# A change to a kernel

A Trainium2 kernel in Tile. Each change is traced through the code before it is run; then its result is given, and at the end why.

## The inputs

From the reference program:

~~~python
D_MODEL = 1024
BATCH = 1
SEQ = 256
DEPTH = 4
GRID_W = 64
CTX_LEN = 256
N_MIXERS = 3
D_FF = 4 * D_MODEL
RMS_EPS = 1e-6
ROPE_BASE = 10000.0
Q_BLOCK = 128
FOURIER_GROUPS = 4
DIFF_HEADS = D_MODEL // 128
DIFF_HEAD_DIM = D_MODEL // (2 * DIFF_HEADS)
DIFF_V_DIM = 2 * DIFF_HEAD_DIM
MLA_HEADS = 16
MLA_NOPE_DIM = 64
MLA_ROPE_DIM = 32
MLA_V_DIM = 64
MLA_Q_RANK = 256
MLA_KV_RANK = 128
MLA_DOWN = MLA_Q_RANK + MLA_KV_RANK + MLA_ROPE_DIM
N_FOURIER = (DEPTH + 2) // 3
N_DIFF = (DEPTH + 1) // 3
N_MLA = DEPTH // 3
DEPTH_2 = 2
N_META = 16
BLOCK = 128
EPS = 1e-6
D_INNER = 2 * D_MODEL
SSD_HEAD_DIM = 64
SSD_HEADS = D_INNER // SSD_HEAD_DIM
SSD_GROUPS = 8
SSD_HEADS_PER_GROUP = SSD_HEADS // SSD_GROUPS
SSD_STATE = 128
CONV_WIDTH = 4
CONV_DIM = D_INNER + 2 * SSD_GROUPS * SSD_STATE
ATTN_HEAD_DIM = 64
ATTN_Q_HEADS = D_MODEL // ATTN_HEAD_DIM
ATTN_KV_HEADS = ATTN_Q_HEADS // 4
ATTN_REP = ATTN_Q_HEADS // ATTN_KV_HEADS
D_ATTN = ATTN_Q_HEADS * ATTN_HEAD_DIM
def setup_inputs(seed=0):
    out = dict(first_inputs(seed))
    for name, value in second_inputs(seed + 1).items():
        if name != "x":
            out[name + "_2"] = value
    return out
def setup_inputs(seed=0):
    import zlib
    import numpy as np
    out = dict(_drawn_inputs(seed))
    spreads = {}
    factors = {'fourier_b': 4.533,
     'diff_lambda_q1': 8.0,
     'diff_subln_g': 4.603,
     'mla_q_norm_g': 8.0,
     'mla_kv_norm_g': 8.0,
     'norm1_g_2': 2.787,
     'b_gate_2': 8.0,
     'conv_b_2': 6.111,
     'd_skip_2': 30.722,
     'ssd_norm_g_2': 4.14,
     'q_norm_g_2': 8.0,
     'k_norm_g_2': 8.0,
     'sinks_2': 8.0}
    for name, (base, spread) in spreads.items():
        noise = np.random.default_rng([zlib.crc32(name.encode()), seed]).standard_normal(out[name].shape)
        drawn = base * np.exp(spread * noise) if base else spread * noise
        out[name] = jnp.asarray(drawn.astype(out[name].dtype))
    for name, factor in factors.items():
        out[name] = (out[name] * factor).astype(out[name].dtype)
    return out
~~~

## The kernel

This version passes the check below. Parts that the changes do not touch are left out, as marked.

~~~python
import math
from contextlib import ExitStack
from types import SimpleNamespace
import numpy as np
import concourse.bass as bass
import concourse.tile as tile
from concourse import mybir
F32 = mybir.dt.float32
F32R = mybir.dt.float32r
I32 = mybir.dt.int32
AF = mybir.ActivationFunctionType
ALU = mybir.AluOpType
AX = mybir.AxisListType
P = 128
# ... lines 15 to 17 left out
NL = 256
# ... lines 19 to 105 left out
def prep(inp):
    f = {k: np.asarray(v) for k, v in inp.items()}
    o = dict(_constants())
    o["xtok"] = np.concatenate([f["x"][0], f["ctx"][0]], axis=0).reshape(4, P, 2, 512).transpose(0, 2, 1, 3)
# ... lines 110 to 130 left out
    wq, wk, wv = np.split(f["diff_w_qkv"][0], 3, axis=1)
    o["diff_w"] = np.concatenate(
        [_units(w, 8, 256)[:, 0] for w in (wk, wv, wq, f["diff_w_o"][0])])
    lam = np.stack([f["diff_lambda_q1"][0], f["diff_lambda_k1"][0],
                    f["diff_lambda_q2"][0], f["diff_lambda_k2"][0]])
    o["lam"] = np.ascontiguousarray(np.broadcast_to(lam.reshape(1, 256), (P, 256)))
    mv = [f["diff_subln_g"][0].reshape(P, 1), _vecT(f["mla_q_norm_g"][0]),
          _vecT(f["mla_kv_norm_g"][0])]
    o["mixv"] = np.ascontiguousarray(np.concatenate(mv, axis=1))
    wd = f["mla_w_down"][0]
    wd = np.concatenate([wd[:, :384]] + [wd[:, 384:416]] * 4, axis=1)
    o["mla_wd"] = _units(wd, 8, 256)[:, 0]
    wq = f["mla_w_uq"][0].reshape(256, 16, 96)
    wq = np.concatenate([wq[:, :, 64:].reshape(256, 512), wq[:, :, :64].reshape(256, 1024)], axis=1)
    o["mla_wuq"] = _units(wq, 2, 768)[:, 0]
    wkv = f["mla_w_ukv"][0].reshape(P, 16, 2, 64).transpose(0, 2, 1, 3).reshape(P, 2048)
    o["mla_wukv"] = np.ascontiguousarray(wkv)
    o["mla_wo"] = _units(f["mla_w_o"][0], 8, 256)[:, 0]
    pm = _rot_perm()
    qcols = np.empty((8, 2, 64), np.int64)
    for t in range(8):
        for h in range(2):
            qh = (2 * (t // 4) + h) * 4 + t % 4
            qcols[t, h] = qh * 64 + np.arange(64)
    arows = qcols.reshape(-1)
    qperm = qcols[:, :, pm].reshape(-1)
    kperm = (np.arange(4)[:, None] * 64 + pm[None, :]).reshape(-1)
    u, v2, dtw, wdn, wad, wo2, up, dn = [], [], [], [], [], [], [], []
    for l in range(DEPTH2):
        w = f["w_in_2"][l]
        z, xbc, dt, q, k, v, gt = np.split(w, [2048, 6144, 6176, 7200, 7456, 7712], axis=1)
        cols = []
        for g in range(8):
            cols += [xbc[:, 256 * g:256 * g + 256], xbc[:, 2048 + 128 * g:2176 + 128 * g],
                     xbc[:, 3072 + 128 * g:3200 + 128 * g], z[:, 256 * g:256 * g + 256]]
        big = np.concatenate(cols + [k[:, kperm], q[:, qperm], v, gt], axis=1)
        u.append(_units(big, 8, 256)[:, 0])
        dtw.append(_units(dt, 8, 32)[0, 0])
        wdn.append(_units(f["w_ssd_down_2"][l], 8, 256))
        wad.append(_units(f["w_attn_down_2"][l][arows], 8, 256)[:, 0])
        wo2.append(_units(f["w_o_2"][l], 8, 256)[:, 0])
        up.append(_units(f["w_mlp_up_2"][l], 8, 256)[:, 0])
        dn.append(_units(f["w_mlp_down_2"][l], 8, 256).swapaxes(0, 1))
        cw = f["conv_w_2"][l].reshape(4, 32, P).transpose(2, 1, 0).reshape(P, 128)
        cb = _vecT(f["conv_b_2"][l])
        dtb = np.broadcast_to(f["dt_bias_2"][l], (P, 32))
        al = np.broadcast_to(f["a_log_2"][l], (P, 32))
        dsk = _vecT(np.repeat(f["d_skip_2"][l], 64))
        sg = _vecT(f["ssd_norm_g_2"][l])
        qg = np.tile(f["q_norm_g_2"][l][pm], 2).reshape(P, 1)
        kg = np.tile(f["k_norm_g_2"][l][pm], 2).reshape(P, 1)
        bg = _vecT(f["b_gate_2"][l])
        sk = np.broadcast_to(f["sinks_2"][l][(qcols[:, :, 0] // 64).reshape(-1)], (P, 16))
        v2.append(np.concatenate([cw, cb, dtb, al, dsk, sg, qg, kg, bg, sk], axis=1))
    o["w_in"] = np.stack(u)
    o["w_dt"] = np.stack(dtw)
    o["w_sd"] = np.stack(wdn)
    o["w_ad"] = np.stack(wad)
    o["w_o2"] = np.stack(wo2)
    o["w_up"] = np.stack(up)
    o["w_dn"] = np.stack(dn)
    o["vec2"] = np.ascontiguousarray(np.stack(v2))
    o["metaT"] = np.ascontiguousarray(
        f["meta_tokens_2"].T.reshape(KT, P, NMETA).transpose(1, 0, 2)).reshape(P, KT * NMETA)
    mm = np.zeros((P, 16), np.float32)
    mm[:16] = o.pop("mmask")
    o["mmask"] = mm
    for name, parts in PACKS.items():
        o[name] = np.concatenate([o.pop(k) for k, _ in parts], axis=1)
    return {k: np.ascontiguousarray(v) for k, v in o.items()}
PACKS = {
    "k0": [("ident", 128), ("cT", 16), ("mod_b", 192), ("mixv", 4), ("gains", 120), ("metaT", 128)],
    "mixc": [("rope_d", 512), ("rope_m", 512), ("lam", 256)],
    "k2": [("tri", 144), ("stri", 128), ("hsel", 32), ("rot", 544), ("amask", 416), ("mmask", 16),
           ("last16", 1), ("rsel", 6), ("odd", 1)],
# ... lines 206 to 216 stand in the diff
V2 = dict(cw=0, cb=128, dtb=160, al=192, dsk=224, sg=240, qg=256, kg=257, bg=258, sk=274)
class Body:
    def __init__(self, ctx, tc, I, out, upto=None, dump=None):
        self.ctx, self.tc, self.nc, self.I, self.out = ctx, tc, tc.nc, I, out
        self.upto, self.dump = upto, dump
        self.n = 0
    def nm(self, s):
        self.n += 1
        return f"{s}_{self.n}"
    def pool(self, name, bufs=1, psum=False, ctx=None):
        kw = dict(space=bass.MemoryType.PSUM) if psum else {}
        return (ctx or self.ctx).enter_context(self.tc.tile_pool(name=name, bufs=bufs, **kw))
    def consts(self, name, pool, eng, late=False):
        parts = PACKS[name]
        t = pool.tile([P, sum(n for _, n in parts)], F32, name=name)
        d = eng.dma_start(t, self.I[name])
        if late:
            self.tc.keep_in_program_order(d)
        res, c = {}, 0
        for k, n in parts:
            res[k] = t[:, c:c + n]
            c += n
        return res
    def mm(self, cols=512):
        return self.ps.tile([P, 512], F32, tag="mm", name=self.nm("mm"))
    def aux(self):
        return self.pa.tile([P, 512], F32, tag="aux", name=self.nm("aux"))
    def sm(self, cols, tag=None):
        if tag:
            return self.sp.tile([P, 24], F32, tag=tag, name=self.nm(tag), bufs=2)[:, :cols]
        t = self.sp.tile([P, 16], F32, tag="sm", name=self.nm("sm"))
        return t[:, :cols]
    def g(self, dt=F32):
        return self.gp.tile([P, self.gcols], dt, tag="g", name=self.nm("g"))
    def raw(self, ap, cols):
        r = self.wr.tile([P, 2048], F32, tag="raw", name=self.nm("raw"))
        self.nc.sync.dma_start(r[:, :cols], ap)
        return r
    def loadw(self, ap, kt, c, by="c"):
        nc = self.nc
        n = kt * c
        r = self.raw(ap, n)[:, :n].rearrange("p (k c) -> p k c", c=c)
        halves = []
        for i in range(2):
            if by == "c":
                v, hk, hc = r[:, :, i * c // 2:(i + 1) * c // 2], kt, c // 2
            else:
                v, hk, hc = r[:, i * kt // 2:(i + 1) * kt // 2, :], kt // 2, c
            hi = self.wh.tile([P, 1024], F32R, tag="whi", name=self.nm("whi"))
            lo = self.wl.tile([P, 1024], F32R, tag="wlo", name=self.nm("wlo"))
            hi = hi[:, :hk * hc].rearrange("p (k c) -> p k c", c=hc)
            lo = lo[:, :hk * hc].rearrange("p (k c) -> p k c", c=hc)
            nc.scalar.copy(hi, v)
            nc.vector.tensor_tensor(out=lo, in0=v, in1=hi.bitcast(F32), op=ALU.subtract)
            halves.append((hi, lo))
        if by == "c":
            def get(part, k, c0, c1):
                i = c0 // (c // 2)
                return halves[i][part][:, k, c0 - i * c // 2:c1 - i * c // 2]
        else:
            def get(part, k, c0, c1):
                i = k // (kt // 2)
                return halves[i][part][:, k - i * kt // 2, c0:c1]
        return get
    def mm3(self, ps, w, c0, c1, xs, first=True, last=True):
        mm = self.nc.tensor.matmul
        n = len(xs)
        for k in range(n):
            mm(ps, w(0, k, c0, c1), xs[k][0], start=first and k == 0, stop=False)
            mm(ps, w(0, k, c0, c1), xs[k][1], start=False, stop=False)
        for k in range(n):
            mm(ps, w(1, k, c0, c1), xs[k][0], start=False, stop=last and k == n - 1)
    def linear(self, aps, xs, n, evac, m0=0):
        for u, ap in enumerate(aps):
            w = self.loadw(ap, 8, 256)
            for j in range(2):
                ps = self.mm()
                self.mm3(ps[:, :n], w, j * P, j * P + P, xs)
                evac(m0 + 2 * u + j, ps)
                yield
    def linear_k(self, aps, xs, n, evac, m0=0):
        mm = self.nc.tensor.matmul
        ns = n if isinstance(n, list) else [n] * 2 * len(aps)
        ws = [self.loadw(ap, 8, 256) for ap in aps]
        pss = [self.mm() for _ in range(2 * len(aps))]
        for k in range(8):
            for i, ps in enumerate(pss):
                w = ws[i // 2]
                c0 = (i % 2) * P
                n = ns[i]
                mm(ps[:, :n], w(0, k, c0, c0 + P), xs[k][0][:, :n], start=k == 0, stop=False)
                mm(ps[:, :n], w(0, k, c0, c0 + P), xs[k][1][:, :n], start=False, stop=False)
                mm(ps[:, :n], w(1, k, c0, c0 + P), xs[k][0][:, :n], start=False, stop=k == 7)
            if k < 7:
                yield
# ... lines 312 to 317 stand in the diff
        a, b, lag, q = self.pp
        due = 0.0
        for it in items:
            q.append((it, a(*it)))
            due += rate
            while due >= 1.0:
                next(fill, 0)
                due -= 1.0
            if len(q) > lag:
                it, r = q.pop(0)
                b(*it, r)
    def pipe_end(self, fill, rate):
        a, b, lag, q = self.pp
        while q:
            for _ in range(int(rate)):
                next(fill, 0)
            it, r = q.pop(0)
            b(*it, r)
    def pair(self, n):
        if 2 * n <= self.gcols:
            t = self.g(F32R)
            return t[:, :n], t[:, n:2 * n]
        return self.g(F32R)[:, :n], self.g(F32R)[:, :n]
    def split(self, src):
        nc = self.nc
        n = src.shape[-1]
        hi, lo = self.pair(n)
        nc.scalar.copy(hi, src)
        nc.vector.tensor_tensor(out=lo, in0=src, in1=hi.bitcast(F32), op=ALU.subtract)
        return hi, lo
    def rstd_of(self, ss, dst, scale, eps=None):
        nc = self.nc
        p, n = dst.shape
        wide = n > 32
        tt, ts, stt = nc.vector.tensor_tensor, nc.vector.tensor_scalar, nc.vector.scalar_tensor_tensor
        v, t = [self.tp.tile([P, 512 if wide else 32], F32, tag=w if wide else u, name=self.nm(u), bufs=2)[:p, :n]
                for u, w in (("rv", "t"), ("rt", "t2"))]
        with self.tc.high_priority(AHEAD):
            vs = v.rearrange("p (b j) -> p b j", j=ss.shape[2]) if len(ss.shape) == 3 else v
            if eps is None:
                ts(out=vs, in0=ss, scalar1=scale, scalar2=EPS, op0=ALU.mult, op1=ALU.add)
            else:
                stt(out=vs, in0=ss, scalar=scale, in1=eps, op0=ALU.mult, op1=ALU.add)
            ts(out=dst.bitcast(I32), in0=v.bitcast(I32), scalar1=-0.5, scalar2=float(0x5F3759DF),
               op0=ALU.mult, op1=ALU.add)
            for _ in range(3):
                tt(out=t, in0=dst, in1=dst, op=ALU.mult)
                stt(out=t, in0=t, scalar=-0.5, in1=v, op0=ALU.mult, op1=ALU.mult)
                stt(out=dst, in0=t, scalar=1.5, in1=dst, op0=ALU.add, op1=ALU.mult)
    def blocks(self, n):
        return (n + P - 1) // P
    def rows(self, cols):
        t = self.rp.tile([P, 32], F32, tag="r", name=self.nm("r"))
        return t[:, :cols]
    def colsum(self, ss, sqs, ones, n):
        for g in range(self.blocks(n)):
            c0 = min(g * P, n - P)
            for i, sq in enumerate(sqs):
                self.nc.tensor.matmul(ss[:, g], sq[:, c0:c0 + P], ones, start=i == 0, stop=i == len(sqs) - 1)
    def rowsum(self, ss, j, nj, sqs, sel, n):
        w = sel[:, 96 - 32 * j:224 - 32 * j]
        for i, sq in enumerate(sqs):
            self.nc.tensor.matmul(ss[:, :n], w, sq[:, :n], start=j == 0 and i == 0,
                                  stop=j == nj - 1 and i == len(sqs) - 1)
    def turn(self, ss, n, wins=None):
        rows = P
        wins = wins or [min(g * P, n - P) for g in range(self.blocks(n))]
        nb = len(wins)
        t = self.tp.tile([P, 272], F32, tag="rs", name=self.nm("rs"), bufs=1)
        self.nc.scalar.copy(t[:rows, :n], ss[:rows, :n])
        pt = self.aux()
        for g, c0 in enumerate(wins):
            self.nc.tensor.transpose(pt[:, rows * g:rows * g + rows], t[:rows, c0:c0 + P], self.ident[:rows, :rows])
        return pt[:, :rows * nb].rearrange("p (b r) -> p b r", r=rows)
    def row_roots(self, ss, n, scale):
# ... lines 393 to 424 left out
    def sumsq(self, xs, n):
        nc = self.nc
        acc = None
        for k, x in enumerate(xs):
# ... lines 429 to 465 left out
    def mod_b(self, uu, sb, dst):
        nc = self.nc
        pt = self.aux()
        for b in range(2):
            nc.tensor.transpose(pt[:, b * P:b * P + P], sb[:, b * P:b * P + P], self.ident)
        c0 = 2 * uu
        t2 = self.sm(4)
        nc.vector.tensor_reduce(
            out=t2.rearrange("p (b j) -> p b j", j=2),
            in_=pt[:, :256].rearrange("p (b g q) -> p b q g", g=4, q=32)[:, :, 0:2, :],
# ... lines 476 to 479 left out
    def mod_units(self, units, dst, where="r"):
        prev = None
        for i, uu in enumerate(units):
# ... lines 483 to 516 left out
    def norm_new(self, asc, mod, shc):
        nb = self.nb = SimpleNamespace(asc=asc, mod=mod, shc=shc, done=set(), bc={})
        nb.acc = self.tp.tile([P, 512], F32, tag="sqa", name=self.nm("sqa"), bufs=2)
        nb.hs = [self.pair(NF) for _ in range(KT)]
# ... lines 521 to 528 left out
    def norm_mod(self, s, k):
# ... lines 530 to 533 left out
        _, c0, c1 = BOTH[s]
# ... lines 535 to 560 left out
    def head(self, aps, evac, ns=(NF,) * 4):
        nb, mm = self.nb, self.nc.tensor.matmul
        ws = [self.loadw(ap, 8, 256) for ap in aps]
        pss = [self.mm() for _ in range(4)]
# ... lines 565 to 618 left out
    def pre_head(self, aps, evac, c0=0):
# ... lines 620 to 623 left out
        pss = [self.mm() for _ in range(4)]
# ... lines 625 to 662 left out
    def final_add(self, m):
        nc = self.nc
        if m == 0:
            self.fin = [self.tp.tile([P, 512], F32, tag="sqa", name=self.nm("sqa"), bufs=2) for _ in range(2)]
        x, xm, g = self.x[m][:, :NL], self.xt[m][:, :L2], self.gains[:, 64 + m:65 + m]
        for i, (v, acc) in enumerate(zip((x, xm), self.fin)):
# ... lines 669 to 677 left out
    def final_rstd(self):
# ... lines 679 to 681 left out
        for c, acc, c0 in [(i, self.fin[0], i * P) for i in range(2)] + [(2 + i, self.fin[1], w) for i, w in enumerate(wins)]:
# ... lines 683 to 743 left out
    def start(self, mod):
# ... lines 745 to 766 left out
        for s in range(2):
# ... lines 768 to 775 left out
            for tt in range(2):
                for h in range(2):
                    x = xk[2 * s + tt, h]
                    hi, lo = self.pair(512)
                    last = nc.scalar.activation(hi, x, AF.Copy, scale=r[:, tt:tt + 1])
# ... lines 781 to 810 left out
        with self.tc.issue_after(last.ins), self.tc.issue_after(mlast.ins):
# ... lines 812 to 839 left out
        for g in range(MIXG):
            for half in range(2):
                pq = [self.mm(), self.mm()]
                for i in range(2):
                    first = True
                    for kk in range(2):
# ... lines 846 to 848 left out
                        for n_, (a, b) in enumerate(((c2[i][0], uh), (c2[i][1], uh), (c2[i][0], ul))):
# ... lines 850 to 869 left out
        self.drain(self.mod_units([8, 9, 10, 11], mod, "rggr"))
# ... lines 871 to 874 left out
        for m, ps in enumerate(pss):
# ... lines 876 to 883 left out
        for _ in range(5):
            next(pend)
        self.nb.asc = self.norm_scale(0, 4, 4, mod)
        for _ in self.tail([I["fourier_w"][0, u] for u in (2, 3)], fs, ev, 4):
            next(pend, 0)
        self.drain(pend)
# ... lines 890 to 980 left out
    def transpose_p(self, p, pts, qi):
# ... lines 982 to 985 left out
        for i, pt in enumerate(pts):
            nc.scalar.copy(pt[:, :, qi * P:qi * P + P],
                           ps[:, 256 * i:256 * i + 256].rearrange("p (j q) -> p j q", q=P))
    def diff(self, mod, nxt):
        nc = self.nc
        I = self.I
        lam_init = 0.8 - 0.6 * math.exp(-0.3 * 1)
        self.mixc = self.consts("mixc", self.mixp, nc.sync, True)
        rope, lamv = self.mixc["rope_d"], self.mixc["lam"]
        cos, sin = rope[:, 0:256], rope[:, 256:512]
        pr = self.mixp.tile([P, 2, 64], F32, name="lampr")
        lv = lamv.rearrange("p (a b e) -> p a b e", a=2, b=2)
        nc.vector.tensor_tensor(out=pr, in0=lv[:, :, 0, :], in1=lv[:, :, 1, :], op=ALU.mult)
        l2 = self.mixp.tile([P, 2], F32, name="l2")
        nc.vector.tensor_reduce(out=l2, in_=pr, axis=AX.X, op=ALU.add)
        nc.scalar.activation(l2, l2, AF.Exp)
        nlam = self.mixp.tile([P, 1], F32, name="nlam")
        nc.vector.tensor_tensor(out=nlam, in0=l2[:, 1:2], in1=l2[:, 0:1], op=ALU.subtract)
        nc.vector.tensor_scalar(out=nlam, in0=nlam, scalar1=lam_init, scalar2=None, op0=ALU.subtract)
        sg = self.mixp.tile([P, 1], F32, name="sg")
        nc.vector.tensor_scalar(out=sg, in0=self.mixv[:, 0:1], scalar1=1 - lam_init, scalar2=None,
                                op0=ALU.mult)
        ks, qs, vs = {}, {}, {}
        def ev_rope(dst):
            def ev(m, ps):
                t = self.g()
                self.rope_tile(ps, t, cos, sin, 0, P, 256, SWAP16)
                nc.scalar.copy(t[:, 256:512], ps[:, 256:512])
                dst[m] = t
            return ev
        def kq(g):
            yield from self.linear([I["diff_w"][g]], hs, 512, ev_rope(ks), m0=2 * g)
            yield from self.linear([I["diff_w"][8 + g]], hs, 512, ev_rope(qs), m0=2 * g)
        def val(g):
            w = self.loadw(I["diff_w"][4 + g], 8, 256, by="k")
            for j2 in range(2):
                vs[g, j2] = self.g()[:, :512].rearrange("p (j e) -> p j e", e=256)
            for j in range(4):
                ps = self.mm()
                sl = slice(j * P, j * P + P)
                for k in range(8):
                    nc.tensor.matmul(ps[:, :256], hs[k][0][:, sl], w(0, k, 0, 256), start=k == 0, stop=False)
                    nc.tensor.matmul(ps[:, :256], hs[k][0][:, sl], w(1, k, 0, 256), start=False, stop=False)
                    nc.tensor.matmul(ps[:, :256], hs[k][1][:, sl], w(0, k, 0, 256), start=False, stop=k == 7)
                nc.scalar.copy(vs[g, j // 2][:, j % 2, :], ps[:, :256])
                yield
        scale = 64.0 ** -0.5
        os_, of, kx = {}, {}, {}
        dac, dss, dr = [self.mixp.tile([P, 32], F32, name=nm_) for nm_ in ("dac", "dss", "dr")]
        def keys(h):
            kx[h] = self.split(ks.pop(h)[:, :512])
        def scores(h, it):
            self.rows_add(RATES[1])
            nq, k0, nk = (1, 0, 512) if it < 2 else (2, 256, 256)
            if h == 0 and it == 0:
                keys(0)
            q = self.split(qs[h][:, it * P:(it + nq) * P])
            if it == 2 and h < 7:
                keys(h + 1)
            s = [self.aux(), self.aux()]
            for c in range(nq):
                for n_, (a, b) in enumerate(((0, 0), (0, 1), (1, 0))):
                    for i in range(2):
                        r = slice(64 * i, 64 * i + 64)
                        nc.tensor.matmul(s[i][:, c * nk:c * nk + nk], q[a][r, c * P:c * P + P],
                                         kx[h][b][r, k0:k0 + nk], start=n_ == 0, stop=n_ == 2)
            mx, nm, ac, r = [self.sm(4)[:, :2 * nq] for _ in range(4)]
            for i in range(2):
                nc.vector.tensor_reduce(out=mx[:, i * nq:i * nq + nq], in_=s[i].rearrange("p (c k) -> p c k", c=nq),
                                        axis=AX.X, op=ALU.max)
            nc.vector.tensor_scalar(out=nm, in0=mx, scalar1=-scale, scalar2=None, op0=ALU.mult)
            es = [self.g() for _ in range(2)]
            c0 = 4 * h + it
            for i in (1, 0):
                for c in range(nq):
                    nc.scalar.activation(es[i][:, c * nk:c * nk + nk], s[i][:, c * nk:c * nk + nk], AF.Exp,
                                         bias=nm[:, i * nq + c:i * nq + c + 1], scale=scale,
                                         accum_out=ac[:, c:c + 1] if i else dac[:, c0 + c:c0 + c + 1])
            nc.vector.reciprocal(r[:, :nq], ac[:, :nq])
            nc.vector.scalar_tensor_tensor(out=r[:, :nq], in0=r[:, :nq], scalar=nlam, in1=dac[:, c0:c0 + nq],
                                           op0=ALU.mult, op1=ALU.mult)
            for c in range(nq):
                sl = slice(c * nk, c * nk + nk)
# ... lines 1069 to 1082 stand in the diff
            nj = 4 // nq
            for j in range(4):
                jk = j if it < 2 else 2 + j % 2
                nc.tensor.matmul(o[:, j // nj * P:j // nj * P + P], pt[:, j * P:j * P + P],
                                 vs[g, jk // 2][:, jk % 2, e0:e0 + P], start=j % nj == 0, stop=j % nj == nj - 1)
            nc.scalar.copy(of[h][:, it * P:(it + nq) * P], o[:, :nq * P])
            sq = self.tp.tile([P, 512], F32, tag="sq", name=self.nm("sq"), bufs=2)
            for c in range(nq):
                nc.scalar.activation(sq[:, c * P:c * P + P], o[:, c * P:c * P + P], AF.Square,
                                     accum_out=dss[:, 4 * h + it + c:4 * h + it + c + 1])
            if it == 2:
                hc = slice(4 * h, 4 * h + 4)
                ep = self.sm(4)
                nc.vector.scalar_tensor_tensor(out=ep, in0=dac[:, hc], scalar=EPS, in1=dac[:, hc],
                                               op0=ALU.mult, op1=ALU.mult)
                self.rstd_of(dss[:, hc], dr[:, hc], 1.0 / P, ep)
                o3 = of[h].rearrange("p (q e) -> p q e", e=P)
                nc.vector.tensor_tensor(out=o3, in0=o3, in1=dr[:, hc].unsqueeze(2).to_broadcast([P, 4, P]), op=ALU.mult)
        def finish(h):
            ps = self.aux()
            o = of.pop(h)
            for j in range(4):
                nc.tensor.transpose(ps[:, j * P:j * P + P], o[:, j * P:j * P + P], self.ident)
            hi, lo = self.pair(512)
            nc.scalar.activation(hi, ps, AF.Copy, scale=sg)
            nc.vector.scalar_tensor_tensor(out=lo, in0=ps, scalar=sg, in1=hi.bitcast(F32), op0=ALU.mult,
                                           op1=ALU.subtract)
            os_[h] = (hi, lo)
        def ev_kq0(m, ps):
            ev_rope(ks if m < 2 else qs)(m % 2, ps)
        def qkv(g):
            yield from kq(g)
            yield from val(g)
        def out(m, ps, streams=BOTH):
            if m == 0:
                self.rows_to(12)
                nxt()
            self.resid(m, ps, streams, mod, 2)
            self.norm_add(m, streams[0][1], streams[-1][2])
        yield from self.head([I["diff_w"][0], I["diff_w"][8]], ev_kq0)
# ... lines 1123 to 1147 stand in the diff
        I = self.I
        rope = self.mixc["rope_m"]
        cos, sin = rope[:, 0:256], rope[:, 256:512]
        down = {}
        def ev(m, ps):
            if m == 3:
                t = self.g()
                self.rope_tile(ps, t, cos, sin, 0, P, 256, SWAP8)
                nc.scalar.copy(t[:, 256:512], ps[:, 256:512])
                down["kr"] = t
            else:
                n = NL if m < 2 else NF
                t = self.g()
                nc.scalar.copy(t[:, :n], ps[:, :n])
                sq = self.g()
                nc.scalar.activation(sq[:, :n], ps[:, :n], AF.Square)
                down[m] = (t, sq)
        yield from self.head([I["mla_wd"][0], I["mla_wd"][1]], ev, (NL, NL, NF, NF))
        def nrm(ms, scale, n):
            bc = self.rstd_bcast([down[m][1][:, :n] for m in ms], n, scale)
            res = []
            for m in ms:
                t = self.tp.tile([P, 512], F32, tag="t", name=self.nm("t"), bufs=2)
                nc.vector.scalar_tensor_tensor(out=t[:, :n], in0=down[m][0][:, :n],
                                               scalar=self.mixv[:, 1 + m:2 + m], in1=bc[:, :n],
                                               op0=ALU.mult, op1=ALU.mult)
                res.append(self.split(t[:, :n]))
            return res
        cqn = nrm([0, 1], 1.0 / 256, NL)
        wq = [self.loadw(I["mla_wuq"][0], 2, 768, by="k")]
        qr = []
        for t in range(4):
            ps = self.mm()
            self.mm3(ps[:, :NL], wq[0], t * P, t * P + P, cqn)
            r = self.g()
            self.rope_tile(ps, r, cos, sin, 0, P, NL, SWAP8)
            qr.append(r)
            yield
        kvn = nrm([2], 1.0 / 128, NF)
        wkv = self.loadw(I["mla_wukv"], 1, 2048)
        vs = {}
        for j in range(4):
            for hf in range(2):
                vs[j, hf] = self.g()
                for q2 in range(2):
                    ps = self.mm()
                    sl = slice(j * P, j * P + P)
                    c0 = 1024 + hf * 512 + q2 * 256
                    for a, b, st, sp in ((kvn[0][0], 0, True, False), (kvn[0][0], 1, False, False),
                                         (kvn[0][1], 0, False, True)):
                        nc.tensor.matmul(ps[:, :256], a[:, sl], wkv(b, 0, c0, c0 + 256), start=st, stop=sp)
                    nc.scalar.copy(vs[j, hf][:, q2 * 256:q2 * 256 + 256], ps[:, :256])
        yield
        scale = 96.0 ** -0.5
        os_ = {}
        qn, kn, pts, obank = {}, {}, {}, {}
        def keys(hp):
            ps = self.mm()
            self.mm3(ps, wkv, hp * P, hp * P + P, kvn)
            for i in range(2):
                t = self.g()
                nc.scalar.copy(t[0:64, :512], ps[64 * i:64 * i + 64, :])
                nc.vector.tensor_copy(t[64:96, :512], down["kr"][64:96, :512])
                kn[2 * hp + i] = t
        def queries(hp):
            ps = self.mm()
            if hp < 2:
                self.mm3(ps[:, :NL], wq[0], 512 + hp * P, 640 + hp * P, cqn)
            else:
                if hp == 2:
                    wq.append(self.loadw(I["mla_wuq"][1], 2, 768, by="k"))
                self.mm3(ps[:, :NL], wq[1], (hp - 2) * P, (hp - 1) * P, cqn)
            t = self.g()
            for i in range(2):
                h = 2 * hp + i
# ... lines 1223 to 1226 left out
        def scores(h, qi):
            self.rows_add(RATES[3])
            s = self.aux()
            nc.tensor.matmul(s, qn[h][:, qi * P:qi * P + P], kn[h][0:96, :512], start=True, stop=True)
            mx = self.sm(1)
            nc.vector.tensor_reduce(out=mx, in_=s, axis=AX.X, op=ALU.max)
            nm = self.sm(1)
            nc.vector.tensor_scalar(out=nm, in0=mx, scalar1=-scale, scalar2=None, op0=ALU.mult)
            p = self.g()
            ac = self.sm(1)
            nc.scalar.activation(p[:, :512], s, AF.Exp, bias=nm, scale=scale, accum_out=ac)
            r = self.sm(1)
            nc.vector.reciprocal(r, ac)
            nc.vector.tensor_scalar(out=p[:, :512], in0=p[:, :512], scalar1=r, scalar2=None, op0=ALU.mult)
            return p
        def values(h, qi, p):
            hp, i = h // 2, h % 2
            if qi == 0:
                pts[h] = [self.g()[:, :512].rearrange("p (j q) -> p j q", q=256) for _ in range(2)]
            self.transpose_p(p, pts[h], qi)
            if i == 1 and qi == 1:
                o = self.aux()
                for j in range(4):
                    for ii in range(2):
                        hf, e0 = (2 * hp + ii) // 8, ((2 * hp + ii) % 8) * 64
                        nc.tensor.matmul(o[64 * ii:64 * ii + 64, 0:256], vs[j, hf][:, e0:e0 + 64],
                                         pts[2 * hp + ii][j // 2][:, j % 2], start=j == 0, stop=j == 3)
                os_[hp] = self.split(o[:, :NL])
# ... lines 1255 to 1269 left out
        for _ in range(LEAD):
            next(pj)
        wo = self.linear_k([I["mla_wo"][0], I["mla_wo"][1]], os_, NL, out)
        for hp in range(8):
            items = [(h, qi) for h in (2 * hp, 2 * hp + 1) for qi in range(2)]
            fill = pj if hp < 7 else wo
            if hp == 0:
                self.pipe_begin(scores, values, 2)
            self.pipe_feed(items, fill, 0.5 if hp < 7 else 1)
            yield
        self.pipe_end(wo, 1)
        self.drain(wo)
        yield from self.linear([I["mla_wo"][u] for u in (2, 3)], [os_[h] for h in range(8)], NL, out, m0=4)
    def run(self, gen, rate, start=0, early=iter(())):
        for i, _ in enumerate(gen):
            if i >= 2:
                next(early, 0)
# ... lines 1287 to 1293 left out
    def rows_to(self, n):
        while self.rows_n < n:
            next(self.rows_gen, 0)
            self.rows_n += 1
    def chain(self, *gens):
        for g_ in gens:
            yield from g_
# ... lines 1301 to 1309 left out
    def drain(self, g):
        for _ in g:
            pass
# ... lines 1313 to 1334 left out
    def first(self):
        nc, I = self.nc, self.I
        with ExitStack() as ctx:
            self.x = [t[:, NMETA:] for t in self.xt]
            self.mixp = self.pool("mixp", ctx=ctx)
            self.gp = self.pool("gp", 41, ctx=ctx)
            self.gcols = 520
            mp = self.pool("modp", ctx=ctx)
# ... lines 1343 to 1356 left out
            self.rows_gen = self.chain(self.mod_rows(1, (2,) * 6, mods[1]),
# ... lines 1358 to 1360 left out
            for l in range(DEPTH):
# ... lines 1362 to 1383 left out
                elif l == 1:
                    self.drain(self.diff(mod, nxt_mlp))
                elif l == 2:
                    self.drain(self.mla(BOTH[:1], mod, nxt_mlp))
                    n, streams = NL, BOTH[:1]
                else:
                    self.drain(self.fourier(mod, nxt_mlp))
# ... lines 1391 to 1404 left out
                self.run(mlp, (RATES[0], RATES[2], RATES[4], 0)[l], START,
# ... lines 1406 to 1410 left out
    def dt_path(self, hs, l, v):
# ... lines 1412 to 1420 left out
        pt = self.aux()
        for j, c0 in enumerate(toks):
            nc.tensor.transpose(pt[:, 32 * j:32 * j + 32], raw[:, c0:c0 + P], self.ident[0:32, 0:32])
        tt, ts, stt = nc.vector.tensor_tensor, nc.vector.tensor_scalar, nc.vector.scalar_tensor_tensor
        y, e, z, z2, q = [self.g()[:, :96] for _ in range(5)]
        bias = v("dtb", 32)
        tt(out=y.rearrange("p (j h) -> p j h", h=32), in0=pt[:, 0:96].rearrange("p (j h) -> p j h", h=32),
# ... lines 1428 to 1482 left out
    def ssd_group(self, g, xs, B, C, zs, us):
# ... lines 1484 to 1487 left out
        o0, nq = self.o0, L2 - self.o0
        tt = nc.vector.tensor_tensor
        xdt = []
        for j, c0 in enumerate((0, 128, 144)):
            pt = self.aux()
            for i in range(2):
                nc.tensor.transpose(pt[:, i * P:i * P + P], xs[i][:, c0:c0 + P], self.ident)
            t = self.xd.tile([P, 256], F32, tag=f"xdt{j}", name=self.nm("xdt"))
            tt(out=t.rearrange("p (h e) -> p h e", e=64), in0=pt[:, :256].rearrange("p (h e) -> p h e", e=64),
# ... lines 1497 to 1569 left out
    def ssd_norm(self, half, us):
# ... lines 1571 to 1573 left out
        nq = L2 - self.o0
        for gg in range(4):
            bc = self.aux()
            b = nc.tensor.matmul(bc[:, :nq], self.rsel[:, gg:gg + 1].to_broadcast([P, P]), r, start=True, stop=True)
            self.tc.keep_in_program_order(b)
# ... lines 1579 to 1584 left out
    def qk_ev(self, v, dst):
# ... lines 1586 to 1588 left out
        def flush():
            for jj, t in enumerate(grp):
# ... lines 1591 to 1636 left out
    def attention(self, qt, kt, vT, qr, os_, fill, rate):
# ... lines 1638 to 1640 left out
        o0, nq = self.o0, L2 - self.o0
        va = {}
        for nm_, c0, cn in (("a", 16, 128), ("b", 144, 128), ("m", 0, 16)):
            pt = self.aux()
            for i in range(2):
                nc.tensor.transpose(pt[:, i * P:i * P + P], vT[i][:, c0:c0 + P], self.ident)
            t = self.vz if nm_ == "m" else self.sc.tile([cn, 256], F32, tag="v" + nm_, name=self.nm("v"))
            nc.scalar.copy(t[0:cn], pt[0:cn, 0:256])
            va[nm_] = t
        if not o0:
# ... lines 1651 to 1679 left out
            pt = self.aux()
            for t in range(16):
                nc.tensor.transpose(pt[0:16, 16 * t:16 * t + 16], s3[:, t], self.ident[0:16, 0:16])
            nc.scalar.copy(self.mz[0:16], pt[0:16, 0:256])
        yield
        def probs(t):
            sms, mx = [], self.sm(4)
            ss = [[self.aux(), self.aux()] for _ in range(2)]
            for b, cn in enumerate((144, 272)):
# ... lines 1689 to 1713 left out
            for i in range(2):
                for b, (c0, cn) in enumerate(((0, 144), (144, 272))):
# ... lines 1716 to 1722 left out
            for i in range(2):
                for b, (c0, cn) in enumerate(((0, 144), (144, 272))):
# ... lines 1725 to 1760 left out
        self.pipe_begin(probs, apply, 1)
        self.pipe_feed([(t,) for t in range(8)], fill, rate)
        self.pipe_end(fill, int(rate))
        yield
    def second(self):
        nc, I = self.nc, self.I
        n = L2
        with ExitStack() as ctx:
            kp = self.pool("k2", ctx=ctx)
# ... lines 1770 to 1797 left out
            self.gp = self.pool("g2", 54, ctx=ctx)
            self.gcols = L2
            self.xd = self.pool("xd", 2, ctx=ctx)
            self.sc = self.pool("sc", 1, ctx=ctx)
            for l in range(DEPTH2):
                self.vec = self.sc.tile([P, 290], F32, tag="vec", name=self.nm("vec"))
                nc.sync.dma_start(self.vec, I["vec2"][l])
                def v(nm_, cnt):
                    return self.vec[:, V2[nm_]:V2[nm_] + cnt]
# ... lines 1807 to 1843 left out
                for u in order[2:4]:
                    xs, nu, c0 = part(u, nb.xp, xq)
                    for _ in self.linear([W[u]], xs, nu, lambda m, ps, c0=c0: ev_g3(m, *self.pre_ev(ps, c0)), m0=2 * u):
                        for _ in range(2):
# ... lines 1848 to 1852 left out
                lg = self.chain(*(self.linear([W[u]], *part(u, hs, hq)[:2], ev_g3, m0=2 * u) for u in order[4:]))
                next(lg)
                dtp = self.dt_path(hs, l, v)
                next(dtp)
                for _ in range(NDT):
                    next(lg)
                self.drain(dtp)
# ... lines 1860 to 1876 left out
                fill = iter(())
                for g in range(8):
                    sg_ = self.ssd_group(g, (grp[g, 0], grp[g, 1]), grp[g, 2], grp[g, 3], (grp[g, 4], grp[g, 5]), us)
                    nl, nf = SCHED[g]
                    for i in range(4):
                        next(sg_, 0)
                        if (g, i) == (4, 2):
                            fill = sd(0, self.ssd_norm(0, us))
                        for _ in range((i + 1) * nl // 4 - i * nl // 4):
                            next(lg, 0)
                        for _ in range((i + 1) * nf // 4 - i * nf // 4):
                            next(fill, 0)
                    self.drain(sg_)
                    yield
                self.drain(fill)
# ... lines 1892 to 1898 left out
                def chain(*gens):
                    for g_ in gens:
                        yield from g_
                fill = chain(sd1, lgt)
                yield from self.attention([qk[2 + i] for i in range(8)], [qk[0], qk[1]], [qk[10], qk[11]],
                                          [qk["r", i] for i in range(2)], os_, fill, 2.7)
                self.drain(fill)
# ... lines 1906 to 1937 left out
    def build(self):
# ... lines 1939 to 1950 left out
        self.drain(self.second())
def kernel(**inputs):
# ... lines 1953 to 1956 left out
    I = {k: nc.dram_tensor(f"in_{k}", list(a.shape), F32, kind="ExternalInput").ap() for k, a in arrays.items()}
    out = nc.dram_tensor("out_0", [KT, P, NL], F32, kind="ExternalOutput").ap()
    with tile.TileContext(nc) as tc:
        with ExitStack() as ctx:
            Body(ctx, tc, I, out).build()
    r = run_bass_kernel_spmd(nc, [{f"in_{k}": a for k, a in arrays.items()}], core_ids=[0])
    y = r.results[0]["out_0"].reshape(D, NL)
    return np.ascontiguousarray(y.T).reshape(1, NL, D)
~~~

## The check

Each version is built for the chip and then run in the instruction-level simulator with its race detector on. The run must end, and the outputs must be finite and agree with the reference within bounds. A version can fail by a data race, a semaphore race, a deadlock, NaN or inf, wrong values, a read of memory that it has not written, or a refusal by the build. The simulator fills memory that was never written with NaN and refuses most reads of bytes that still belong to an earlier tile. Tile gives a tile its slot at its first write; tiles of one tag take their slots in the order in which the code first writes them, while other ready work may be reordered; a deadlock over slots is found when the kernel is built.

## Change 1, to the kernel above

~~~diff
--- before.py
+++ after.py
@@ -206,11 +206,11 @@
 }
 NDT = 5
 AHEAD = 200
-RATES = (0.35, 0.13, 0.6, 0.0, 0.3)
+RATES = (0.35, 0.05, 0.6, 0.0, 0.3)
 START = 12
 LEAD = 2
-DIFF_WO = (0, 1, 1, 1, 1, 0, 3)
-DIFF_FIN = ((0, 1), (2, 3), (4,), (5,), (6,), ())
+DIFF_FIN = ((0,), (1, 2), (3,), (4,), (5,), (6,))
+DIFF_QKV = (1, 2, 1, 1, 2, 1) * 2 + (1,) * 6 + (2,)
 ORDER = [2, 5, 8, 11, 0, 1, 3, 4, 6, 7, 9, 10] + list(range(12, 24))
 SCHED = ((6, 0), (6, 0), (6, 0), (6, 0), (6, 1), (4, 3), (0, 2), (0, 2))
 BOTH = [(0, 0, NL), (1, NL, NF)]
@@ -312,6 +312,14 @@
         for i, ps in enumerate(pss):
             evac(m0 + i, ps)
         yield
+    def in_order(self):
+        nc, keep = self.nc, self.tc.keep_in_program_order
+        ctx = ExitStack()
+        for nm_ in ("matmul", "transpose"):
+            f = getattr(nc.tensor, nm_)
+            setattr(nc.tensor, nm_, lambda *a, f=f, **k: keep(f(*a, **k)))
+            ctx.callback(delattr, nc.tensor, nm_)
+        return ctx
     def pipe_begin(self, a, b, lag):
         self.pp = (a, b, lag, [])
     def pipe_feed(self, items, fill, rate):
@@ -1069,14 +1077,16 @@
                 nc.vector.scalar_tensor_tensor(out=es[0][:, sl], in0=es[1][:, sl], scalar=r[:, c:c + 1],
                                                in1=es[0][:, sl], op0=ALU.mult, op1=ALU.add)
             return es[0]
-        def values(h, it, p):
-            g, e0 = h // 2, (h % 2) * P
-            nq = 1 if it < 2 else 2
+        def turned(h, it, p):
             ps = self.aux()
             for j in range(4):
                 nc.tensor.transpose(ps[:, j * P:j * P + P], p[:, j * P:j * P + P], self.ident)
             pt = self.g()[:, :512]
             nc.scalar.copy(pt, ps)
+            return pt
+        def values(h, it, pt):
+            g, e0 = h // 2, (h % 2) * P
+            nq = 1 if it < 2 else 2
             if it == 0:
                 of[h] = self.g()[:, :512]
             o = self.aux()
@@ -1123,25 +1133,30 @@
         hs = self.nb.hs
         yield from val(0)
         wo = self.linear_k([I["diff_w"][12], I["diff_w"][13]], os_, 512, out)
-        for g in range(4):
-            items = [(h, it) for h in (2 * g, 2 * g + 1) for it in range(3)]
-            fill = qkv(g + 1) if g < 3 else wo
-            if g == 0:
-                self.pipe_begin(scores, values, 1)
-            if g < 3:
-                self.pipe_feed(items, fill, 4 / 3)
-                self.drain(fill)
-            else:
-                for i, it in enumerate(items):
-                    self.pipe_feed([it], wo, DIFF_WO[i])
-                    for h in DIFF_FIN[i]:
+        items = [(h, it) for h in range(8) for it in range(3)]
+        fill = self.chain(*(qkv(g) for g in (1, 2, 3)))
+        last = None
+        with self.in_order():
+            for i, it in enumerate(items):
+                pt = turned(*last) if last else None
+                p = scores(*it)
+                if last:
+                    values(*last[:2], pt)
+                last = (*it, p)
+                j = i - 18
+                for _ in range(DIFF_QKV[i] if i < 19 else 0):
+                    next(fill)
+                if j >= 0:
+                    if j > 0:
+                        next(wo)
+                    for h in DIFF_FIN[j]:
                         finish(h)
-            yield
-        self.pipe_end(wo, 0)
-        for _ in range(DIFF_WO[6]):
             next(wo)
-        finish(7)
-        self.drain(wo)
+            values(*last[:2], turned(*last))
+            next(wo)
+            finish(7)
+            self.drain(wo)
+        yield
         yield from self.tail([I["diff_w"][12 + u] for u in (2, 3)], [os_[h] for h in range(8)], out, 4)
     def mla(self, streams, mod, nxt):
         nc = self.nc
~~~

### Trace

1. The diff, hunk by hunk.
- Constants: `RATES[1]` goes from 0.13 to 0.05. `DIFF_WO` is removed, `DIFF_FIN` is reshaped and `DIFF_QKV` is new.
- `in_order`: replaces `nc.tensor.matmul` and `nc.tensor.transpose` with wrappers that call `keep_in_program_order`.
- `values` splits. `turned` has one `aux` bank, four transposes and a `g` tile `pt`; `values` takes `pt`.
- Main loop: 24 items, a single chained qkv fill, and new positions for `next(wo)` and `finish`. Tags touched include `g` (41 slots), `aux`, `mm`, `raw`, `whi`, `wlo`.

2. Does `next(fill)`, which has no default, run past the generator? `linear` with one ap yields twice, so `kq` yields 4; `val` yields 4 (`for j in range(4)`). That is 8 per group and 24 over groups 1 to 3. `DIFF_QKV` is (1,2,1,1,2,1)*2 = 16, plus 6, plus 2 = 24, over 12+6+1 = 19 entries, matching `if i < 19`. The 24th next stops at the last yield of `val(3)`, after its copy. There is no StopIteration and no work is left.

3. Are `ks` and `qs` present before they are read? Item i = 3h+it.
- First trip, i=0: `keys(0)` and `qs[0]` come from `self.head(..., ev_kq0)`. At i=2 `keys(1)` uses the same head.
- i=5 (h=1, it=2): `keys(2)` needs fill step 1; items 0 to 4 gave 7. i=6 needs `qs[2]`, step 3; 8 are done.
- i=11: `keys(4)` needs step 9; 15 are done. i=12: 16 are done, so `qs[4]` exists.
- i=17: `keys(6)` needs step 17; 16+5 = 21 are done. i=18 needs `qs[6]`, step 19; 22 are done. i=20 calls `keys(7)` after all 24.

4. Is `vs` written before `values` reads it? Group 1 is first read by `values(2,0)` at i=7, with 8 steps done at i=6. Group 2 is first read at i=13, with 16 done at i=12. Group 3 is the tight one: `values(6,0)` runs at i=19 and reads `vs[3, jk // 2]` for all four j, steps 21 to 24. Item 18 enters with 22 done, its own `values` is (5,2), which reads `vs[2, 1]`, and then its two nexts make 24. The final `(2,)` entry closes this before i=19.

5. Does the `wo` projection meet each `os_[k]` after `finish(k)`? `linear_k` does k=0 on the first next and yields for k=0 to 6; its eighth next does k=7 and the evacuation.
- j=0: finish(0), no next.
- j=1: k=0, then finish 1 and 2. j=2: k=1, then finish 3. j=3: k=2, then 4. j=4: k=3, then 5. j=5: k=4, then 6.
- After the loop: k=5 reads `os_[5]`; `values(7,2)`; k=6 reads `os_[6]`; `finish(7)`; the drain does k=7.
`finish(5)` at i=22 needs `values(5,2)`, done at i=18; `finish(6)` at i=23 needs `values(6,2)`, done at i=21. Seven bare nexts out of eight yields raise nothing, and no key is missing.

6. Does the last item come out whole? After i=23 `last` is (7,2,p), and `values(*last[:2], turned(*last))` handles it. At i=0 `last` is None and both calls are skipped. `pt` is written by `nc.scalar.copy(pt, ps)` over 512 columns and read as `pt[:, j * P:j * P + P]`, the same 512. For it=2, `nq` is 2 and `nj` is 2: groups j=0,1 and j=2,3 run one after the other in bank `o`. The second start clears the bits of a group already finished, and the data stays, as the Trainium skill's PSUM page states. Nothing interleaves accumulation within that bank.

7. Do the `g` tiles fit in 41 slots? `gcols` is 520, so a 512 pair takes two tiles and a 128 or 256 pair takes one. At i=17, when `es` is written: `hs` 16, `vs[2]` 2, `vs[3,0]` 1, `kx[5]` and `kx[6]` 4, `ks[7]` 1, `qs[6..7]` 2, `q` 1, `of[0..5]` 6, `pt` 1, `es` 2: 36. While `keys(6)` is being written, `ks[6]` and possibly `qs[5]` are there, but `es` is not: 36 again. At i=18: 16+2+1+1+2+2+6+1+1+2 = 34; the later nexts write `vs[3,1]`, and then the readers of `hs` end. From i=19, 16 slots are free, against `os_` growing to 16. The margin is about 5, apart from any `g` use inside `rows_add`, whose lines are left out.

8. PSUM banks: `turned` holds one `aux` until its copy, `scores` holds two, `values` one, `finish` one. In program order each is read out before the next function's banks are needed, so at most two are live there. For `mm`, the fill holds one at a time and ends at i=18; `wo` takes four at i=19. They do not coexist in code order, and `whi`/`wlo` follow the same boundary.

9. Can forced TensorE order close a cycle with slot waits? Such a cycle needs a tile whose release depends on a matmul written later than the one that waits for its slot. Steps 7 and 8 give a feasible walk in written order: every tile is freed by earlier lines before its slot is required. Forcing matmuls to that order adds edges only from earlier to later lines, as does slot order.

10. `RATES[1]` at 0.05: over 24 items about one row unit instead of three. `out` at m=0 still runs `self.rows_to(12)` before `nxt()` and `self.resid(... mod, 2)`, so the same rows are written before use. The rows code is left out, so whether it takes `mm` is not shown. A first-row-unit demand there would depend only on that unseen code.

11. `in_order` itself: `f=f` binds each original; `ctx.callback(delattr, nc.tensor, nm_)` evaluates the name at once; the `with` body contains no `yield`, so `diff` is never suspended with the wrapper in place. `linear_k` reads `self.nc.tensor.matmul` at its first next, inside the block. It rests on `nc.tensor` being one object that accepts attributes, and on `keep` accepting what `transpose` returns; `keep_in_program_order(b)` already takes a matmul's result in `ssd_norm`. In the lines shown for this block no caller uses the returned value. The printed lines neither prove nor refute the attribute part.

12. Data hazards from the new order: `values(h,2)` now runs after `scores(h+1,0)`, as the lag of one already gave. It reads `dac[:, 4h:4h+4]`; `scores(h+1,0)` writes column 4h+4, which is disjoint. `self.pp` is no longer set here, but `mla` calls `pipe_begin` at hp=0 before feeding.

13. Weighing: all counts agree exactly, and forced order follows a feasible written order. The riskiest new access is `values(6,0)` reading `vs[3,1]` at i=19, closed by the last entry of `DIFF_QKV`, `(2,)`. Residual risk lies in the method patching (a refusal by the build) and in unseen slot users (deadlock). The forecast is a pass.

Verdict before the run: it passes the check (chance of passing: 84 in 100).

### Result

The version passed the check. It also gave the right result on a Trainium2 chip.

## Why change 1 passed

A near version read memory that it had not written, or went out of bounds:

~~~text
RuntimeError: Attempt to read data for sbuf tensor g_1104_5866 (id: 898) accessed memory that's potentially conflicting with
  - g_1093_5839 (line 249, 
~~~

From that version to this one:

~~~diff
--- before.py
+++ after.py
@@ -211,4 +211,5 @@
 LEAD = 2
 DIFF_FIN = ((0,), (1, 2), (3,), (4,), (5,), (6,))
+DIFF_QKV = (1, 2, 1, 1, 2, 1) * 2 + (1,) * 6 + (2,)
 ORDER = [2, 5, 8, 11, 0, 1, 3, 4, 6, 7, 9, 10] + list(range(12, 24))
 SCHED = ((6, 0), (6, 0), (6, 0), (6, 0), (6, 1), (4, 3), (0, 2), (0, 2))
@@ -1144,5 +1145,5 @@
                 last = (*it, p)
                 j = i - 18
-                for _ in range((i + 1) * 22 // 18 - i * 22 // 18 if j < 0 else 2 if j == 0 else 0):
+                for _ in range(DIFF_QKV[i] if i < 19 else 0):
                     next(fill)
                 if j >= 0:
~~~

The easiest place to break is a value tile read before the fill has written it. `qkv(g)` takes 8 nexts, the last four writing the quarters of `vs[g, 0]` and `vs[g, 1]`. `values(4,0)` runs at i=13 and reads all four quarters of group 2, so 16 nexts must be done by the end of i=12. `DIFF_QKV` gives 16 over its first twelve entries and 17 with i=12. Groups 1 and 3 need 8 by i=6 and 24 by i=18; it gives 9 and 24.

The near version's `(i + 1) * 22 // 18 - i * 22 // 18` telescopes to 13 * 22 // 18 = 15 by i=12. It meets group 1 exactly (8) and group 3 (24), but the last quarter of `vs[2, 1]` is written only during i=13, after `values(4,0)`. The third quarter had already given that `g` tile its slot, so the unwritten half likely still held an older tile's bytes. The message fits, naming two `g` tiles; it is cut off and does not name this pair. The replaced loop was protected by `self.drain(fill)` before the next group. The deciding rule comes from the code's write order; the refusal comes from the checker.

The trace in hindsight. The forecast was right. Step 4 decided it: it set the fill count against the first `values` of each group. Step 4's 8 and 16 are the counts on entering i=6 and i=12; at the reads 9 and 17 are done. It called group 3 the tight one, which is so (24 of 24), but the near version already met group 3 and missed group 2 by one. The result settles the open doubts of step 11 (patching methods on `nc.tensor`), step 7 (slot margin with `rows_add` unseen) and step 10 (row units beside the `mm` banks); steps 7 and 10 rested partly on left-out lines.

To carry over. When a drain per group is replaced by a fixed count of generator steps per item, compute the running count before the first reader of every group, middle ones included; a matching total does not show that each group is written in time.
